# A change to a kernel

A Trainium2 kernel in raw Bass. Each change is traced through the code before it is run; then its result is given, and at the end why.

## The inputs

From the reference program:

~~~python
D_MODEL = 1024
BATCH = 1
SEQ = 256
DEPTH = 2
EPS = 1e-6
A_HEADS = 4
A_DK = 128
A_DV = 128
A_CONV = 4
A_CHUNK = 64
A_W = A_HEADS * A_DK
B_HEADS = 4
B_DK = 128
B_DV = 128
B_CHUNK = 64
B_W = B_HEADS * B_DK
C_PAIRS = ((128, 1), (512, 4), (2048, 16))
C_GROUPS = 3
C_HEADS = 4
C_DH = 128
C_BLOCK = 128
C_W = C_HEADS * C_DH
REL_BUCKETS = 32
REL_MAX_DIST = 2048
D_FF = 2816
N_EXPERTS = 8
TOP_K = 2
D_FF_EXPERT = 3584
IN_SPLITS = (3 * A_W, A_HEADS, A_HEADS, A_HEADS * A_DV,
             B_W, B_W, B_HEADS * B_DV, B_HEADS * B_DV,
             3 * C_GROUPS * C_W,
             3 * D_MODEL)
D_IN = 3 * A_W + 2 * A_HEADS + A_HEADS * A_DV + 2 * B_W + 2 * B_HEADS * B_DV + 3 * C_GROUPS * C_W + 3 * D_MODEL
kernel_name = "hybrid_deltanet_hgrn2_dilated_moe"
_drawn_inputs = setup_inputs
def setup_inputs(seed: int = 0) -> dict:
    key = jax.random.key(seed)
    ks = jax.random.split(key, 26)
    f32 = jnp.float32
    n_dense = (DEPTH + 1) // 2
    n_moe = DEPTH // 2
    def nrm(k, shape, fan_in):
        return jax.random.normal(k, shape, f32) * (fan_in ** -0.5)
    def gain(k, shape):
        return 1.0 + 0.02 * jax.random.normal(k, shape, f32)
    dt = jnp.exp(jax.random.uniform(ks[5], (DEPTH, A_HEADS), f32, math.log(0.001), math.log(0.1)))
    return {
        "x": jax.random.normal(ks[0], (BATCH, SEQ, D_MODEL), f32),
        "w_in": nrm(ks[1], (DEPTH, D_MODEL, D_IN), D_MODEL),
        "norm_mix": gain(ks[2], (DEPTH, D_MODEL)),
        "conv_a": nrm(ks[3], (DEPTH, A_CONV, 3 * A_W), A_CONV),
        "a_log": jnp.log(jax.random.uniform(ks[4], (DEPTH, A_HEADS), f32, 1.0, 16.0)),
        "dt_bias": dt + jnp.log(-jnp.expm1(-dt)),
        "gnorm_a": gain(ks[6], (DEPTH, A_DV)),
        "lb_logits": jax.random.normal(ks[7], (DEPTH, B_W), f32),
        "gnorm_b": gain(ks[8], (DEPTH, B_DV)),
        "qnorm_c": gain(ks[9], (DEPTH, C_GROUPS, C_DH)),
        "knorm_c": gain(ks[10], (DEPTH, C_GROUPS, C_DH)),
        "rel_bias": 0.2 * jax.random.normal(ks[11], (REL_BUCKETS, C_GROUPS * C_HEADS), f32),
        "w_br_a": nrm(ks[12], (DEPTH, A_HEADS * A_DV, D_MODEL), A_HEADS * A_DV),
        "w_br_b": nrm(ks[13], (DEPTH, B_HEADS * B_DV, D_MODEL), B_HEADS * B_DV),
        "w_br_c": nrm(ks[14], (DEPTH, C_W, D_MODEL), C_W),
        "w_out": nrm(ks[15], (DEPTH, D_MODEL, D_MODEL), D_MODEL),
        "norm_ffn": gain(ks[16], (DEPTH, D_MODEL)),
        "ffn_w1": nrm(ks[17], (n_dense, D_MODEL, D_FF), D_MODEL),
        "ffn_w3": nrm(ks[18], (n_dense, D_MODEL, D_FF), D_MODEL),
        "ffn_w2": nrm(ks[19], (n_dense, D_FF, D_MODEL), D_FF),
        "router": nrm(ks[20], (n_moe, D_MODEL, N_EXPERTS), D_MODEL),
        "moe_w1": nrm(ks[21], (n_moe, N_EXPERTS, D_MODEL, D_FF_EXPERT), D_MODEL),
        "moe_w3": nrm(ks[22], (n_moe, N_EXPERTS, D_MODEL, D_FF_EXPERT), D_MODEL),
        "moe_w2": nrm(ks[23], (n_moe, N_EXPERTS, D_FF_EXPERT, D_MODEL), D_FF_EXPERT),
    }
def setup_inputs(seed=0):
    import zlib
    import numpy as np
    out = dict(_drawn_inputs(seed))
    spreads = {}
    factors = {'gnorm_b': 3.368, 'qnorm_c': 8.0, 'knorm_c': 8.0, 'gnorm_a': 3.386, 'rel_bias': 3.654}
    for name, (base, spread) in spreads.items():
        noise = np.random.default_rng([zlib.crc32(name.encode()), seed]).standard_normal(out[name].shape)
        drawn = base * np.exp(spread * noise) if base else spread * noise
        out[name] = __import__('jax').numpy.asarray(drawn.astype(out[name].dtype))
    for name, factor in factors.items():
        out[name] = (out[name] * factor).astype(out[name].dtype)
    return out
~~~

## The kernel

This version passes the check below. Parts that the changes do not touch are left out, as marked.

~~~python
import math
from contextlib import ExitStack, contextmanager
import concourse.bass as bass
import numpy as np
from concourse import mybir
F32 = mybir.dt.float32
F32R = mybir.dt.float32r
I32 = mybir.dt.int32
U32 = mybir.dt.uint32
ALU = mybir.AluOpType
ACT = mybir.ActivationFunctionType
AX = mybir.AxisListType
P = 128
T = 256
TT = T // P
D = 1024
# ... lines 17 to 27 left out
E = 8
FF, FFE = 2816, 3584
SUB = 256
# ... lines 31 to 42 left out
U_GATES, U_C, U_BR, U_OUT, U_FF = 16, 28, 46, 52, 56
U_DENSE = 3 * (FF // SUB)
LAYER_U = (0, U_FF + U_DENSE)
U_END = LAYER_U[1] + U_FF
STEPS_DENSE = FF // SUB
SUBE = 512
STEPS_EXPERT = FFE // SUBE
UNITS_EXPERT = 6 * STEPS_EXPERT
N_ROW_LOADS = 7
EXPERT_R = STEPS_EXPERT
PAIRS = E // 2
SPREAD = E - 1
K_ID, K_LE, K_GT, K_M0, K_MT, K_N = 0, 1, 2, 3, 4, 11
LEVELS = 7
R_CONV, R_LB, R_GA, R_GB, R_QN, R_KN, R_FN, R_N = 0, 96, 104, 106, 108, 114, 120, 128
DIST = 384
def shape_constants():
# ... lines 60 to 64 left out
    masks = np.stack([t.astype(np.float32) for t in tiles], 1)
# ... lines 66 to 78 left out
    return masks, buckets
class Signal:
    def __init__(self, ctx, nc, name, per_layer=1, ahead=0):
        self.sem = ctx.enter_context(nc.semaphore(name))
# ... lines 83 to 85 left out
    def count(self, n):
        return n + self.ahead
class Program:
# ... lines 89 to 99 left out
    def loop(self, eng, trips, steps, rounds=1):
        with eng.Fori(0, trips) as i:
# ... lines 102 to 105 left out
            assert self.n - n == steps, f"{self.n - n} steps in a turn, not {steps}"
            assert self.u - u == 6 * rounds, f"{self.u - u} units in a turn"
            self.turn, self.rounds = turn, r
        self.n, self.u = n + trips * steps, u + trips * 6 * rounds
def build(ctx, nc, dram):
    cursor = nc.sbuf_base + (-nc.sbuf_base) % 128
    def sb(name, shape, dtype=F32, at=None):
        nonlocal cursor
        size = int(np.prod(shape[1:])) * 4
# ... lines 115 to 117 left out
        assert at + size <= nc.sbuf_usable_end, (name, at + size - nc.sbuf_usable_end)
        return nc.alloc_sbuf_tensor_at(name, shape, dtype, offset=at)
# ... lines 120 to 128 left out
    consts = sb("consts", [P, K_N, P])
# ... lines 130 to 142 left out
    ident, le, gt = consts[:, K_ID, :], consts[:, K_LE, :], consts[:, K_GT, :]
# ... lines 144 to 162 left out
    hn = sb("hn", [P, TT, D], at=c0)
# ... lines 164 to 184 left out
    rows = sb("rows", [P, P], at=u0)
# ... lines 186 to 212 left out
    PS = ctx.enter_context(nc.psum_tensor("PS", [P, 8, 512], F32))
# ... lines 214 to 221 left out
    unit_used = signal("unit_used")
    act_step = signal("act_step")
    dve_step = signal("dve_step")
    x_here = [signal(f"x_here{t}") for t in range(TT)]
    first_here = signal("first_here")
    masks_here = signal("masks_here")
    rows_here = signal("rows_here")
# ... lines 229 to 351 left out
    e_rows_here = signal("e_rows_here")
# ... lines 353 to 369 left out
    def wide(ap, n):
        return ap.unsqueeze(2).broadcast_to([P, ap.shape[1], n])
    def over(ap, m):
        return ap.unsqueeze(1).broadcast_to([P, m, ap.shape[1]])
    ones = ones_t[:, :]
# ... lines 375 to 377 left out
    def p_kept(lv, c):
        return c if lv == 1 else 4 * lv - 5 + 2 * c
    block = ctx.enter_context(nc.Block())
    @block.tensor
    def _(pe):
        prog = Program(None)
        for sig in (c_Td, e_done, pickT_done, f_gT):
            pe.sem_inc(sig.sem, sig.ahead)
        def products(out, a_hi, a_lo, b_hi, b_lo, first, last):
            pe.matmul(out, a_hi, b_hi, start=first, stop=False, skip_group_check=True)
            pe.matmul(out, a_hi, b_lo, start=False, stop=False, skip_group_check=True)
            return pe.matmul(out, a_lo, b_hi, start=False, stop=last, skip_group_check=True)
        def unit_ready(k=0):
            pe.wait_ge(hi_made.sem, prog.unit(1 + k))
            pe.wait_ge(lo_made.sem, prog.unit(1 + k))
            return hi[(prog.u + k) % SPLIT], lo[(prog.u + k) % RAW]
# ... lines 394 to 406 stand in the diff
                    turn(1, 2 * j)
                    turn(1, 2 * j + 1).then_inc(turned.sem, 1)
        def input_ready(L, idx, k):
            if k % 2 == 0:
                pe.wait_ge(actT_lo_made.sem, actT_lo_made.at(L, idx + k // 2))
        def group_T(pair, halves=(0, 1), hold=False, first_of=None):
            for half in halves:
                w_hi, w_lo = unit_ready()
                for ct in range(4):
                    if hold and ct == 2:
                        pe.wait_ge(params_kept.sem, 5)
                    out = PS[:, 2 * pair + ct // 2, (ct % 2) * T:(ct % 2 + 1) * T]
                    for k in range(4):
                        a = half * 4 + k
                        if first_of is not None and ct == 0:
                            input_ready(first_of, 0, k)
# ... lines 423 to 438 left out
        def group_part(pair, half, t):
            w_hi, w_lo = unit_ready()
            for k in range(4):
                a = half * 4 + k
                ins = products(PS[:, 2 * pair + t, :],
                               actT_hi[:, a, t * P:(t + 1) * P], actT_lo[:, a, t * P:(t + 1) * P],
                               unit_view(w_hi, 4)[:, k, :], unit_view(w_lo, 4)[:, k, :],
                               first=half == 0 and k == 0, last=half == 1 and k == 3)
            if t == TT - 1:
                unit_over(ins)
        def heads(fn):
            for h in range(H):
                ins = fn(h)
            return ins
        def mm(out, a, b, first=True, last=True):
# ... lines 454 to 463 stand in the diff
        def parameters():
            pe.wait_ge(table_here.sem, 33)
            for g in range(GROUPS):
                ins = pe.matmul(PS[0:H, 1 + g, 0:DIST], table[:, g * H:(g + 1) * H], picks[:, g, :],
                                start=True, stop=True)
# ... lines 469 to 476 stand in the diff
                               actT_hi[:, k, :], actT_lo[:, k, :], first=k == 0, last=k == KT - 1)
            ins.then_inc(n_done.sem, 1)
        def turn_narrow(b, w):
            pe.wait_ge(n_kept.sem, w + 1)
            for t in range(TT):
                ins = pe.transpose(PS[:, b, 8 * t:8 * t + 8], narrow[:, t * P:(t + 1) * P], ident[0:8, 0:8])
# ... lines 483 to 490 stand in the diff
            pe.wait_ge(actT_lo_made.sem, actT_lo_made.at(L, 3))
            pe.wait_ge(ab_split.sem, 2)
            narrow_product(7, L)
            group_T(0, (1,))
            if L == 0:
                pe.wait_ge(params_kept.sem, 5)
            turn_narrow(4, L).then_inc(ab_done.sem, 1)
            group_T(1)
            pe.wait_ge(a_raw.sem, a_raw.at(L, 5))
            group_T(0)
            pe.wait_ge(a_raw.sem, a_raw.at(L, 11))
            group_nat(1)
            pe.wait_ge(ab_read.sem, ab_read.at(L))
            if L == 0:
                pe.wait_ge(masks_here.sem, 16)
            pe.wait_ge(a_g.sem, a_g.at(L))
            mm(PS[:, 4, 0:H], gt, a_s[:, 8, 0:H])
            mm(PS[:, 4, H:2 * H], le, a_s[:, 8, H:2 * H]).then_inc(a_cum.sem, 1)
# ... lines 509 to 516 left out
        def deltanet(L):
# ... lines 518 to 529 left out
            for n, (made, c, src, b) in enumerate(((a_qn, 0, t_x, 4), (a_qn, 1, t_x, 7),
                                                   (a_kn, 0, k_nat, 5), (a_kn, 1, k_nat, 0))):
                pe.wait_ge(made.sem, made.at(L, c))
                heads(lambda h: pe.transpose(PS[:, b, hs(h)], src[:, c, h, :], ident)).then_inc(a_back.sem, 1)
            pe.wait_ge(a_v.sem, a_v.at(L, 1))
            for n, (b, lhs, rhs) in enumerate(((6, le, t_m), (1, le, t_m), (2, gt, t_n), (3, gt, t_n))):
# ... lines 536 to 538 left out
                mm(PS[:, b, :], lhs, rhs[:, n % 2].rearrange("p h j -> p (h j)")).then_inc(a_dec.sem, 1)
            qT, kT = a_act[:, 0:H, :], a_act[:, H:2 * H, :]
            pe.wait_ge(a_T.sem, a_T.at(L, 3))
            for n, (b, c, rhs) in enumerate(((4, 0, kT), (7, 1, kT), (5, 0, qT), (0, 1, qT))):
                heads(lambda h: mm(PS[:, b, hs(h)], kT[:, h, c * P:(c + 1) * P],
# ... lines 544 to 550 left out
            def off_by_x(lv, c):
                pe.wait_ge(a_No.sem, a_No.at(L, 2 * lv - 3 + c if lv > 1 else 0))
                pe.wait_ge(a_X.sem, a_X.at(L, 2 * lv - 3 + c if lv > 1 else 0))
                heads(lambda h: mm(PS[:, 4 + c, hs(h)], t_w[:, c, h, :], t_x[:, c, h, :])).then_inc(a_P.sem, 1)
# ... lines 555 to 557 left out
            for lv in range(1, LEVELS - 1):
                for c in range(TT):
                    pe.wait_ge(a_kept.sem, a_kept.at(L, p_kept(lv, c)))
                    heads(lambda h: mm(PS[:, 6 + c, hs(h)], t_y[:, c, h, :], t_m[:, c, h, :])).then_inc(a_XP.sem, 1)
# ... lines 562 to 565 left out
            for c in range(TT):
                pe.wait_ge(a_kept.sem, a_kept.at(L, p_kept(LEVELS - 1, c)))
                heads(lambda h: mm(PS[:, c, hs(h)], t_m[:, c, h, :], t_y[:, c, h, :])).then_inc(a_XT.sem, 1)
            pe.wait_ge(a_r0.sem, a_r0.at(L))
            pe.wait_ge(a_Y.sem, a_Y.at(L, 1))
            heads(lambda h: mm(PS[:, 4, hs(h)], t_y[:, 0, h, :], t_w[:, 0, h, :])).then_inc(a_vn.sem, 1)
            pe.wait_ge(a_vc.sem, a_vc.at(L, 0))
            pe.wait_ge(a_kg.sem, a_kg.at(L))
            heads(lambda h: mm(PS[:, 5, hs(h)], t_v[:, 0, h, :], t_x[:, 0, h, :])).then_inc(a_S.sem, 1)
            pe.wait_ge(a_attn.sem, a_attn.at(L, 1))
            pe.wait_ge(gate_tanh.sem, gate_tanh.at(L, 2))
            heads(lambda h: mm(PS[:, 2, hs(h)], attn[:, 0, h, :], t_x[:, 0, h, :])).then_inc(a_o.sem, 1)
            pe.wait_ge(a_Sc.sem, a_Sc.at(L))
            heads(lambda h: mm(PS[:, 6, hs(h)], kT[:, h, P:T], t_x[:, 1, h, :])).then_inc(a_kS.sem, 1)
            heads(lambda h: mm(PS[:, 7, hs(h)], qT[:, h, P:T], t_x[:, 1, h, :])).then_inc(a_qS.sem, 1)
# ... lines 581 to 583 left out
            heads(lambda h: mm(PS[:, 4, hs(h)], t_y[:, 1, h, :], t_w[:, 1, h, :])).then_inc(a_vn.sem, 1)
            pe.wait_ge(a_vc.sem, a_vc.at(L, 1))
            heads(lambda h: mm(PS[:, 3, hs(h)], attn[:, 1, h, :], t_m[:, 0, h, :])).then_inc(a_o.sem, 1)
# ... lines 587 to 590 left out
        def turn_output(L, br, src):
            pe.wait_ge(o_made.sem, o_made.at(L, br))
            for h in range(H):
                for t in range(TT):
                    a = src[:, t, h, :] if len(src.shape) == 4 else src[:, t, hs(h)]
# ... lines 596 to 599 left out
        def hgrn(L):
            units = iter([(g, half) for g in range(1, 6) for half in range(2)])
            for n in range(LEVELS + 2):
                pe.wait_ge(b_qk.sem, b_qk.at(L, n))
                if n == LEVELS + 1:
                    pe.wait_ge(g_tanh.sem, g_tanh.at(L, 4))
                    heads(lambda h: mm(PS[:, 0, hs(h)], b_ke[:, h, 0:P], b_qe[:, h, P:T])).then_inc(b_att.sem, 1)
                else:
# ... lines 608 to 611 left out
                    for c in range(TT):
                        for h in range(H):
                            t = slice(c * P, (c + 1) * P)
                            ins = mm(PS[:, pair + c, hs(h)], k[:, h, t], q[:, h, t])
                    ins.then_inc(b_att.sem, 1)
                for _ in range(1 if n else 2):
# ... lines 618 to 622 left out
            for h in range(H):
                mm(PS[:, 4, hs(h)], b_attn[:, 0, h, :], b_i[:, 0, hs(h)])
                mm(PS[:, 5, hs(h)], b_attn[:, 1, h, :], b_i[:, 1, hs(h)], last=False)
                ins = mm(PS[:, 5, hs(h)], b_attn[:, 2, h, :], b_i[:, 0, hs(h)], first=False)
            ins.then_inc(b_od.sem, 1)
        def dilated(L):
            pe.wait_ge(g_tanh.sem, g_tanh.at(L, 5))
            with prog.loop(pe, GROUPS, 0) as g:
                pe.wait_ge(c_nm.sem, c_nm.count(L * 6 + 2 * g))
                group_nat(0)
                group_nat(1)
                def turn_c(j):
                    pe.wait_ge(c_nm.sem, c_nm.count(L * 6 + 2 * g + j + 1))
                    pe.wait_ge(c_Te.sem, c_Te.count(L * 6 + 2 * g + j))
# ... lines 637 to 642 left out
                pe.wait_ge(c_vc.sem, c_vc.count(L * 3 + g))
# ... lines 644 to 648 left out
            def scores(n):
# ... lines 650 to 655 left out
                for g in range(GROUPS):
                    out = PS[:, g // 2, (g % 2) * T:(g % 2) * T + keys]
                    ins = mm(out, c_qT[:, g * H + h, t * P:(t + 1) * P], c_kT[:, g * H + h, 0:keys])
# ... lines 659 to 667 left out
            def values(n):
# ... lines 669 to 675 left out
                for m, (g, s) in enumerate(tiles(n)):
                    ins = mm(PS[:, 2 + n % 2, 0:P], c_pT[:, m * P:(m + 1) * P],
# ... lines 678 to 758 left out
        def route(t, half):
# ... lines 760 to 763 left out
            for k in range(4 * half, 4 * half + 4):
                ins = mm(PS[:, 2 * t, 0:E], xT[:, t, k, :], router_g[:, k, :], first=k == 0, last=k == KT - 1)
# ... lines 766 to 780 left out
        def dense():
            turn_input(fn, 1, 0, 4)
            def up(m, s, first=False):
                pe.wait_ge(f_gm.sem, f_gm.count(m - 1))
# ... lines 785 to 795 left out
            def down(m, s, first=False, last=False):
                pe.wait_ge(f_lo.sem, f_lo.count(m + 1))
# ... lines 798 to 820 left out
        def gather(n):
            pe.wait_ge(norm_made.sem, norm_made.at(1, 5))
            pe.wait_ge(pick_made.sem, 2 * n + 2)
            for k in range(KT):
                for t in range(TT):
                    ins = mm(PS[:, 6 + k // 4, (k % 4) * P:(k % 4 + 1) * P],
# ... lines 827 to 829 left out
        def find_rows(n):
            pe.wait_ge(pick_made.sem, 2 * n + 2)
            for t in range(TT):
                ins = mm(PS[:, 3, T:T + 1], pick[:, t, :], ids[:, t:t + 1], first=t == 0, last=t == TT - 1)
            ins.then_inc(row_done.sem, 1)
        def turn_rows(n):
            pe.wait_ge(e_rows_here.sem, 16 * n)
# ... lines 837 to 841 left out
        def scatter(n):
            pe.wait_ge(pickT_made.sem, n - SPREAD + 1)
            pe.wait_ge(y_lo_made.sem, y_lo_made.count(n - SPREAD + 1))
            for t in range(TT):
                for half in range(2):
                    for part, src in enumerate((y_hi, y_lo)):
                        ins = pe.matmul(PS[:, 4 + 2 * t + half, :], pickT[:, t, :],
                                        src[:, half * 512:(half + 1) * 512], start=part == 0, stop=part == 1)
                ins.then_inc(s_done.sem, 1)
        def scatter_last(n, turn):
            pe.wait_ge(pickT_made.sem, n - SPREAD + 1)
            for half in range(2):
                if half:
                    pe.wait_ge(y_lo_made.sem, y_lo_made.count(n - SPREAD + 1))
                else:
                    pe.wait_ge(y_lo_half.sem, turn + 1)
                for t in range(TT):
                    for part, src in enumerate((y_hi, y_lo)):
                        ins = pe.matmul(PS[:, 4 + 2 * t + half, :], pickT[:, t, :],
                                        src[:, half * 512:(half + 1) * 512], start=part == 0, stop=part == 1)
                    ins.then_inc((s_done if half else s_half).sem, 1)
        def expert(n, s, turn, first, last):
            base = STEPS_DENSE + STEPS_EXPERT * n
# ... lines 865 to 873 left out
            def turn_f(m):
                pe.wait_ge(f_gm.sem, f_gm.count(m + 1))
# ... lines 876 to 878 left out
            def down(m, first=False, last=False, parts=(0, 1), buf=0):
                pe.wait_ge(f_lo.sem, f_lo.count(m + 1))
# ... lines 881 to 898 left out
            pe.wait_ge(e_lo_made.sem, e_lo_made.count(2 * n + 2))
# ... lines 900 to 912 left out
            if turn and not first:
                pe.wait_ge(s_read.sem, s_read.count((n - SPREAD) * 2 - 1))
# ... lines 915 to 923 left out
            with prog.loop(pe, STEPS_EXPERT - 4, 0) as i:
                step(base + 3 + i)
            if not last:
                if turn and not first:
                    pe.wait_ge(s_read.sem, s_read.count((n - SPREAD) * 2))
# ... lines 929 to 932 left out
            m = base + STEPS_EXPERT - 1
# ... lines 934 to 942 left out
        def experts(turn):
            if turn:
                pe.wait_ge(s_read.sem, s_read.count(2))
# ... lines 946 to 957 left out
        def moe():
# ... lines 959 to 965 left out
            mm(PS[:, 1, 0:E], le, r_t[:, 12, 0:E])
            mm(PS[:, 1, E:2 * E], le, r_t[:, 12, E:2 * E], last=False)
            mm(PS[:, 1, E:2 * E], ones, r_t[:, 12, 0:E], first=False)
            mm(PS[:, 1, 2 * E:3 * E], ones, r_t[:, 12, 0:E], last=False)
            mm(PS[:, 1, 2 * E:3 * E], ones, r_t[:, 12, E:2 * E], first=False).then_inc(r_done.sem, 1)
# ... lines 971 to 979 left out
    def _(act):
# ... lines 981 to 984 left out
        def prep(count):
            for _ in range(count):
                slot = prog.u % RAW
                arrived = 16 * (prog.u // RAW + 1)
                act.wait_ge(raw_full[slot].sem, arrived if prog.rounds is None else arrived + prog.rounds * 16)
                if prog.u >= SPLIT:
                    act.wait_ge(unit_used.sem, prog.unit(1 - SPLIT))
                act.activation(hi[prog.u % SPLIT][:, :], raw[slot][:, :], COPY).then_inc(hi_made.sem, 1)
                prog.u += 1
        def used(L, n):
            act.wait_ge(unit_used.sem, LAYER_U[L] + n)
        def rsqrt_of(out, in_, scale, bias_out, sig):
            act.activation(out, in_, LN, bias=eps_t, scale=scale).then_inc(act_step.sem, 1)
            act.wait_ge(act_step.sem, prog.step())
            act.activation(out, out, EXP, bias=bias_out, scale=-0.5).then_inc(sig.sem, 1)
        def load_tables():
            act.preload_act_table_set(LN_EXP_SET)
        def norm_scale(L, phase, t):
# ... lines 1003 to 1009 stand in the diff
            act.wait_ge(act_step.sem, prog.step())
            act.activation(ln, ss, LN, bias=eps_t, scale=1.0 / D).then_inc(act_step.sem, 1)
            act.wait_ge(act_step.sem, prog.step())
            act.activation(r, ln, EXP, scale=-0.5).then_inc(norm_r.sem, 1)
        def load(dst, src, sig):
# ... lines 1015 to 1032 stand in the diff
            act.wait_ge(ab_here.sem, 48)
            act.activation(ab_hi[:, :, :, :], ab[:, 0:DEPTH, :, :], COPY).then_inc(ab_split.sem, 1)
        def parameters():
            act.wait_ge(params_done.sem, 3)
            act.activation(by_dist[:, :, :], PS[0:H, 1:1 + GROUPS, 0:DIST], COPY).then_inc(params_kept.sem, 1)
            for a, z, scale in ((R_CONV, R_LB, 0.5), (R_LB, R_GA, 1.0), (R_GA, R_QN, 0.5), (R_QN, R_N, 1.0)):
                act.activation(small[:, a:z], PS[:, 3, DIST + a:DIST + z], COPY, scale=scale).then_inc(params_kept.sem, 1)
            act.wait_ge(params_kept.sem, 5)
            act.wait_ge(par_here.sem, 32)
            act.activation(a_rate[:, :, :], a_par[:, 0, :, :], EXP).then_inc(lb_e.sem, 1)
        def turn_input(idx, L, b):
            for j in range(4):
                act.wait_ge(turned.sem, turned.at(L, idx + j))
                act.activation(actT_hi[:, 2 * j:2 * j + 2, :].rearrange("p a b -> p (a b)"),
                               PS[:, b + j, :], COPY).then_inc(actT_hi_made.sem, 1)
        def narrow_kept(b, w):
            act.wait_ge(n_done.sem, w + 1)
            act.activation(narrow[:, :], PS[0:8, b, 0:T], COPY).then_inc(n_kept.sem, 1)
        def mixer(L):
            if L:
                prep(2)
                load_tables()
# ... lines 1055 to 1057 left out
            turn_input(0, L, 0 if L else 4)
# ... lines 1059 to 1066 left out
            def conv_in(g):
# ... lines 1068 to 1070 left out
                for b in range(2):
# ... lines 1072 to 1074 left out
                    for n in range(2):
                        col = R_CONV + (L * TAPS + TAPS - 1) * CT + ct + n
# ... lines 1077 to 1113 left out
            load_tables()
# ... lines 1115 to 1117 left out
        def flat(t):
            return t[:, :, :, :].rearrange("p a b c -> p (a b c)") if len(t.shape) == 4 else \
# ... lines 1120 to 1182 left out
        def output_norm(L, br, src, tmp, made):
            load_tables()
            act.wait_ge(made.sem, made.at(L, made.per_layer - 1))
            act.activation(flat(tmp), flat(src), SQ).then_inc(o_sq.sem, 1)
# ... lines 1187 to 1190 left out
        def turn_output(L, br):
            act.wait_ge(o_T.sem, o_T.at(L, 2 * br + 1))
            col = (R_GA, R_GB)[br] + L
# ... lines 1194 to 1224 left out
        def dilated(L):
            act.wait_ge(o_made.sem, o_made.at(L, 1))
            with prog.loop(act, GROUPS, 2) as g:
                u = LAYER_U[L] + U_C + 6 * g
                def square(j):
                    act.wait_ge(unit_used.sem, u + 2 * j + 2)
                    act.wait_ge(c_ss.sem, c_ss.count(L * 6 + 2 * g + j))
                    act.activation(flat(c_sq), bank(2 * j, 2 * j + 1), SQ).then_inc(c_sqd.sem, 1)
                    act.wait_ge(c_ss.sem, c_ss.count(L * 6 + 2 * g + j + 1))
                    rsqrt_of(stat[:, 8:16], stat[:, 0:8], 1.0 / P, zero_t, c_r)
                def turned_c(j):
                    act.wait_ge(c_Td.sem, c_Td.count(L * 6 + 2 * g + j + 1))
                    dst = (c_qT, c_kT)[j]
                    col = (R_QN, R_KN)[j] + L * GROUPS
                    out, src = dst[:, bass.ds(g * H, H), :].rearrange("p a b -> p (a b)"), bank(4, 5)
                    if j == 0:
                        out, src = (ap.rearrange("p (n i) -> p n i", i=P) for ap in (out, src))
                        src = src[:, :, ::-1]
                    act.activation(out, src, COPY, scale=small[:, bass.ds(g + col, 1)]).then_inc(c_Te.sem, 1)
# ... lines 1244 to 1249 left out
                act.wait_ge(unit_used.sem, u + 6)
# ... lines 1251 to 1295 left out
        def dense():
            load_tables()
# ... lines 1298 to 1301 left out
            turn_input(8, 0, 4)
            U = LAYER_U[0] + U_FF
            def half_step(m, s, used, preps=(1, 2)):
                act.wait_ge(unit_used.sem, used)
                act.wait_ge(f_gm.sem, f_gm.count(m - 1))
# ... lines 1307 to 1309 left out
                act.wait_ge(f_gm.sem, f_gm.count(m + 1))
# ... lines 1311 to 1321 left out
        def tokens(n, s):
            for j in range(2):
                act.wait_ge(e_done.sem, e_done.count(2 * n + j + 1))
                act.activation(e_hi[s][:, 4 * j:4 * j + 4, :].rearrange("p a b -> p (a b)"), bank(6 + j),
                               COPY).then_inc(e_hi_made.sem, 1)
        def results(used):
            act.wait_ge(unit_used.sem, used)
            act.activation(y_hi[:, :], bank(4, 5), COPY).then_inc(y_hi_made.sem, 1)
        def results_out(n, used):
            act.wait_ge(unit_used.sem, used)
            act.wait_ge(fn_out.sem, n * 16 + 32)
            act.activation(y_out[:, :], bank(4, 5), COPY).then_inc(y_hi_made.sem, 1)
        def results_last(turn, used):
            act.wait_ge(y_half.sem, turn + 1)
            act.activation(y_hi[:, 0:512], bank(4), COPY).then_inc(y_hi_half.sem, 1)
            act.wait_ge(unit_used.sem, used)
            act.activation(y_hi[:, 512:D], bank(5), COPY).then_inc(y_hi_made.sem, 1)
        def expert(n, s, turn, U, first, last):
            base = STEPS_DENSE + STEPS_EXPERT * n
            def silu(m, used):
                act.wait_ge(unit_used.sem, used)
                act.wait_ge(f_gm.sem, f_gm.count(m))
                act.activation(f_s[0][:, :], PS[:, 0, :], SILU).then_inc(f_silu.sem, 1)
            def high(m, buf=0):
                act.wait_ge(f_gT.sem, f_gT.count(m - STEPS_DENSE + 1))
# ... lines 1347 to 1360 left out
            if turn or last:
                act.wait_ge(pickT_done.sem, pickT_done.count(n - SPREAD + 1))
# ... lines 1363 to 1366 left out
            with prog.loop(act, STEPS_EXPERT - 3, 0) as i:
# ... lines 1368 to 1374 left out
            m = STEPS_EXPERT - 1
            prep(1)
            silu(base + m, U + 6 * m)
            if last:
# ... lines 1379 to 1381 left out
                results_last(turn, U + UNITS_EXPERT)
# ... lines 1383 to 1386 left out
        def experts(turn):
            U = U_END + E * UNITS_EXPERT * turn
# ... lines 1389 to 1391 left out
            with prog.loop(act, PAIRS - 1, 0, rounds=2 * EXPERT_R) as i:
                for s in (1, 0):
                    expert(i * 2 + (n + 2 - s), s, turn, i * (2 * UNITS_EXPERT) + (U + (2 - s) * UNITS_EXPERT), False, False)
            expert(n + E - 1, 1, turn, U + (E - 1) * UNITS_EXPERT, False, True)
        def moe():
            load_tables()
# ... lines 1398 to 1418 left out
    def _(dve):
# ... lines 1420 to 1422 left out
        def prep(count):
            for _ in range(count):
# ... lines 1425 to 1429 left out
        def used(L, n):
            dve.wait_ge(unit_used.sem, LAYER_U[L] + n)
        def flat(t):
            return t[:, :, :, :].rearrange("p a b c -> p (a b c)") if len(t.shape) == 4 else \
                t[:, :, :].rearrange("p a b -> p (a b)")
        def flat8(t):
            return t[:, :, :, :].rearrange("p a b c -> p (a b) c") if len(t.shape) == 4 else \
# ... lines 1437 to 1449 left out
        def norm(L, phase, t):
            src = x
            dst, g = fn if phase else hn, f_gain[:, :]
            if L == 0 and phase == 0:
                g = PS[:, 0:2, :].rearrange("p a b -> p (a b)")
            dve.wait_ge(norm_r.sem, norm_r.at(L, 2 * phase + t))
            dve.wait_ge(*((gain_here.sem, 16 * (2 * L + phase)) if L or phase else (params_done.sem, 1)))
            for c in ((slice(0, D),), (slice(0, D // 2), slice(D // 2, D)))[t]:
                dve.scalar_tensor_tensor(dst[:, t, c], src[:, t, c], stat[:, 4 + t:5 + t], g[:, c],
# ... lines 1459 to 1464 left out
        lbr = small[:, R_LB:R_LB + 2 * H].rearrange("p (l h) -> p l h", l=2)
        def parameters():
            dve.wait_ge(params_kept.sem, 5)
            dve.wait_ge(ab_here.sem, 48)
            tt(router_g[:, :, :], ab[:, 2, :, :], wide(small[:, R_FN:R_FN + KT], E), ALU.mult).then_inc(router_made.sem, 1)
# ... lines 1470 to 1488 left out
        def turn_input(idx, L, b):
            for j in range(4):
                dve.wait_ge(actT_hi_made.sem, actT_hi_made.at(L, idx + j))
                v = slice(2 * j, 2 * j + 2)
                tt(actT_lo[:, v, :].rearrange("p a b -> p (a b)"), bank(b + j),
                   actT_hi[:, v, :].rearrange("p a b -> p (a b)").bitcast(F32),
                   ALU.subtract).then_inc(actT_lo_made.sem, 1)
        def mixer(L):
# ... lines 1497 to 1501 left out
            turn_input(0, L, 0 if L else 4)
# ... lines 1503 to 1513 left out
            def conv(g):
# ... lines 1515 to 1517 left out
                for tap in range(TAPS - 1):
                    for n in range(H):
                        ct = g * H + n
                        col = R_CONV + (L * TAPS + tap) * CT + ct
                        src, w = a_in[:, ct, tap:tap + T], small[:, col:col + 1]
                        ins = dve.scalar_tensor_tensor(a_act[:, ct, :], src, w, a_act[:, ct, :],
# ... lines 1524 to 1606 left out
        def deltanet(L):
            beta, g, r_q, r_k = (a_s[:, n, :] for n in (0, 8, 15, 16))
            for n, (src, k) in enumerate(((t_w, 0), (t_v, 1))):
                dve.wait_ge(a_sq.sem, a_sq.at(L, 2 + k))
                ins = dve.tensor_reduce(a_s[:, 9 + n, :], flat8(src), AX.X, ALU.add)
# ... lines 1612 to 1641 left out
            tt(flat8(t_x), flat8(t_m), over(consts[:, K_M0, :], 8), ALU.mult).then_inc(dve_step.sem, 1)
# ... lines 1643 to 1645 left out
            def off(lv, c):
                tt(t_w[:, c], t_n[:, c], over(consts[:, K_MT + lv, :], H), ALU.mult).then_inc(a_No.sem, 1)
            dve.wait_ge(a_Nc.sem, a_Nc.at(L, 1))
            tt(flat8(t_w), flat8(t_n), over(consts[:, K_MT + 1, :], 8), ALU.mult).then_inc(a_No.sem, 1)
            tt(flat8(t_y), flat8(t_n), over(consts[:, K_MT, :], 8), ALU.mult).then_inc(dve_step.sem, 1)
# ... lines 1651 to 1697 left out
        def output_norm(L, br, src, sq, gate):
# ... lines 1699 to 1701 left out
            tt(flat8(src), flat8(src), wide(a_s[:, 19, :], P), ALU.mult).then_inc(dve_step.sem, 1)
            dve.wait_ge(dve_step.sem, prog.step())
            if br:
                dve.wait_ge(gate_tanh.sem, gate_tanh.at(L, 2))
                by_sigmoid(flat8(src), flat8(gate), flat8(src)).then_inc(o_made.sem, 1)
            else:
                tt(flat8(src), flat8(src), flat8(gate), ALU.mult).then_inc(o_made.sem, 1)
            dve.wait_ge(o_made.sem, o_made.at(L, br))
        def hgrn(L):
# ... lines 1711 to 1723 left out
            def masked(n):
# ... lines 1725 to 1730 left out
                mask = ident if n == 0 else consts[:, K_MT + n - 1, :]
# ... lines 1732 to 1760 left out
        def dilated(L):
            with prog.loop(dve, GROUPS, 0) as g:
                def normed(j):
# ... lines 1764 to 1766 left out
                    dve.wait_ge(c_Td.sem, c_Td.count(L * 6 + 2 * g + j))
# ... lines 1768 to 1853 left out
        def split_output(L, br):
            col = (R_GA, R_GB)[br] + L
# ... lines 1856 to 1868 left out
        def dense():
            turn_input(8, 0, 4)
            prep(2)
            def half_step(m, s, preps=(1, 2)):
                dve.wait_ge(f_silu.sem, m + 1)
                dve.wait_ge(f_lo.sem, f_lo.count(m - 1))
# ... lines 1875 to 1879 left out
                dve.wait_ge(f_gm.sem, f_gm.count(m + 1))
# ... lines 1881 to 1889 left out
            for t in range(TT):
                dve.wait_ge(*((unit_used.sem, LAYER_U[1]) if t else (x_sum.sem, x_sum.at(0, 2))))
                tt(x[:, t, :], x[:, t, :], bank(4 + 2 * t, 5 + 2 * t), ALU.add).then_inc(x_made.sem, 1)
                dve.wait_ge(x_made.sem, x_made.at(0, 4 + t))
        def choose(n, e, turn):
            dve.wait_ge(e_done.sem, e_done.count(2 * n))
            if turn:
                dve.wait_ge(pickT_done.sem, pickT_done.count(n - SPREAD))
# ... lines 1898 to 1910 left out
        def add_to_x(n, e, t):
            dve.wait_ge(s_done.sem, (n - SPREAD) * 2 + t + 1)
# ... lines 1913 to 1915 left out
        def add_last(n, e, turn):
            for half in range(2):
                h = slice(half * 512, (half + 1) * 512)
                for t in range(TT):
                    if half:
                        dve.wait_ge(s_done.sem, (n - SPREAD) * 2 + t + 1)
                    else:
                        dve.wait_ge(s_half.sem, 2 * turn + t + 1)
                    col = slice(e + t * E, e + t * E + 1)
                    dve.scalar_tensor_tensor(x[:, t, h], bank(4 + 2 * t + half), r_t[:, 15, col], x[:, t, h],
                                             ALU.mult, ALU.add).then_inc((s_read if half else x_half).sem, 1)
        def places():
            dve.wait_ge(slots_here.sem, 6)
            pos, base, val, part = (r_t[:, n, :] for n in (14, 16, 17, 18))
            tt(val, pos, base, ALU.add).then_inc(dve_step.sem, 1)
            dve.wait_ge(dve_step.sem, prog.step())
            dve.scalar_tensor_tensor(val, pos, float(P), val, ALU.is_lt, ALU.mult).then_inc(dve_step.sem, 1)
            dve.wait_ge(dve_step.sem, prog.step())
            for k in range(2):
                tt(part, r_t[:, 4 + k, :], val, ALU.mult).then_inc(dve_step.sem, 1)
                dve.wait_ge(dve_step.sem, prog.step())
                dve.tensor_reduce(r_t[:, 19, k * TT:(k + 1) * TT], part.rearrange("p (t e) -> p t e", t=TT),
                                  AX.X, ALU.add).then_inc(dve_step.sem, 1)
# ... lines 1939 to 1945 stand in the diff
                                     ALU.mult, ALU.add).then_inc(dve_step.sem, 1)
            dve.wait_ge(dve_step.sem, prog.step())
        def results_last(n, turn):
            dve.wait_ge(y_hi_half.sem, turn + 1)
            tt(y_lo[:, 0:512], bank(4), y_hi[:, 0:512].bitcast(F32), ALU.subtract).then_inc(y_lo_half.sem, 1)
            dve.wait_ge(y_hi_made.sem, n + 1)
            tt(y_lo[:, 512:D], bank(5), y_hi[:, 512:D].bitcast(F32), ALU.subtract).then_inc(y_lo_made.sem, 1)
        def results(n):
            dve.wait_ge(y_hi_made.sem, n + 1)
            tt(y_lo[:, :], bank(4, 5), y_hi[:, :].bitcast(F32), ALU.subtract).then_inc(y_lo_made.sem, 1)
        def expert(n, e, s, turn, U, first, last):
            base = STEPS_DENSE + STEPS_EXPERT * n
            def multiply(m, used):
                dve.wait_ge(unit_used.sem, used)
                dve.wait_ge(f_silu.sem, m + 1)
                dve.wait_ge(f_gT.sem, f_gT.count(m - STEPS_DENSE))
# ... lines 1962 to 1992 left out
            if last and turn == 0:
                for i in range(STEPS_EXPERT - 4):
# ... lines 1995 to 2000 left out
            else:
                with prog.loop(dve, STEPS_EXPERT - 4, 0) as i:
# ... lines 2003 to 2009 left out
            m = STEPS_EXPERT - 1
            prep(3)
            multiply(base + m, U + 6 * m + 2)
            if last:
# ... lines 2014 to 2016 left out
                if turn == 0:
                    add_back(STEPS_EXPERT - 4)
# ... lines 2019 to 2023 left out
        def experts(turn):
# ... lines 2025 to 2027 left out
            U = U_END + E * UNITS_EXPERT * turn
# ... lines 2029 to 2032 left out
            with prog.loop(dve, PAIRS - 1, 0, rounds=2 * EXPERT_R) as i:
                for s in (1, 0):
                    expert(i * 2 + (n + 2 - s), i * 2 + (2 - s), s, turn,
                           i * (2 * UNITS_EXPERT) + (U + (2 - s) * UNITS_EXPERT), False, False)
            expert(n + E - 1, E - 1, 1, turn, U + (E - 1) * UNITS_EXPERT, False, True)
            add_last(n + E - 1, E - 1, turn)
        def moe():
# ... lines 2040 to 2091 left out
            tt(r8(6), r8(4), wide(r_t[:, 11, 0:2], E), ALU.mult).then_inc(dve_step.sem, 1)
            dve.wait_ge(dve_step.sem, prog.step())
            tt(r8(7), r8(5), wide(r_t[:, 11, 2:4], E), ALU.mult).then_inc(dve_step.sem, 1)
            dve.wait_ge(dve_step.sem, prog.step())
            tt(r16(15), r16(6), r16(7), ALU.add).then_inc(dve_step.sem, 1)
            dve.wait_ge(dve_step.sem, prog.step())
            prep(1)
            experts(0)
            more = second_turn(dve, prog)
            with dve.If(more > 0):
                prep(3)
                dve.wait_ge(s_read.sem, s_read.count(2))
                experts(1)
        mixer(0)
        dense()
        mixer(1)
# ... lines 2108 to 2113 stand in the diff
        pool.wait_ge(hankel_moved.sem, 16)
        pool.dma_start(bias[:, :, :], bass.AP(hankel_dram.tensor, 0, [[1, P], [DIST, GROUPS * H], [1, T]]))\
            .then_inc(hankel_moved.sem, 16)
        for L in range(DEPTH):
            if L:
                pool.wait_ge(norm_made.sem, norm_made.at(L - 1, 5))
                pool.dma_start(f_gain[:, :], dram["norm_mix"][L:L + 1, :].partition_broadcast(P)
                               .rearrange("q o d -> q (o d)")).then_inc(gain_here.sem, 16)
            pool.wait_ge(o_lo_made.sem, o_lo_made.at(L, 3))
            if L:
                pool.wait_ge(gain_here.sem, 16 * 2 * L)
            pool.dma_start(f_gain[:, :], dram["norm_ffn"][L:L + 1, :].partition_broadcast(P)
                           .rearrange("q o d -> q (o d)")).then_inc(gain_here.sem, 16)
        pool.wait_ge(x_made.sem, x_made.at(1, 3))
        pool.iota(slots_i[:, :], pattern=[[1, 2 * P]], base=0, channel_multiplier=0).then_inc(slots_here.sem, 1)
        pool.wait_ge(slots_here.sem, 1)
# ... lines 2130 to 2135 left out
        pool.iota(slots_i[:, 0:TT * E], pattern=[[0, TT], [P, E]], base=-SPREAD * P, channel_multiplier=0)\
            .then_inc(slots_here.sem, 1)
        pool.wait_ge(slots_here.sem, 5)
        pool.tensor_copy(r_t[:, 16, :], slots_i[:, 0:TT * E]).then_inc(slots_here.sem, 1)
        pool.memset(y_out[:, :], 0.0).then_inc(slots_here.sem, 1)
        pool.wait_ge(norm_made.sem, norm_made.at(1, 5))
        pool.dma_start(fn_dram.rearrange("(t p) d -> p t d", p=P), fn[:, :, :]).then_inc(fn_out.sem, 16)
        pool.wait_ge(fn_out.sem, 16)
        pool.wait_ge(slots_here.sem, 7)
        pool.dma_start(y_dram[SPREAD * P:E * P, :], y_out[:, :]).then_inc(fn_out.sem, 16)
        for n in range(1, E):
            pool.wait_ge(row_made.sem, n + 1)
            if n > 1:
                pool.wait_ge(e_done.sem, e_done.count(2 * n))
            pool.indirect_dma_start(e_rows[:, :], None, fn_dram[:, :],
                                    bass.IndirectOffsetOnAxis(ap=row_i[:, 0:1], axis=0)).then_inc(e_rows_here.sem, 16)
            pool.wait_ge(y_hi_made.sem, n)
# ... lines 2153 to 2158 stand in the diff
    def _(sp):
        prog = Program(None)
        def load(dst, src, sig):
            sp.dma_start(dst, src).then_inc(sig.sem, 16)
        def unit(src, k):
            slot = prog.u % RAW
            if prog.u >= RAW:
                sp.wait_ge(unit_used.sem, prog.unit(1 - RAW))
            load(unit_view(raw[slot], k), src, raw_full[slot])
            prog.u += 1
        def rows_of(ap):
            return ap.rearrange("(k p) n -> p k n", p=P)
        def cols(L, c):
            for half in range(2):
                sl = bass.ds(c, 512) if not isinstance(c, int) else slice(c, c + 512)
# ... lines 2174 to 2182 stand in the diff
        load(ab[:, 2, :, :], rows_of(dram["router"][0]), ab_here)
        for n, name in enumerate(("a_log", "dt_bias")):
            load(a_par[:, n, :, :], dram[name].rearrange("(o l) h -> o l h", o=1).partition_broadcast(P)
                 .rearrange("q o l h -> q (o l) h"), par_here)
        load(consts[:, K_ID + 1:K_N, :], dram["masks"][:, K_ID + 1:K_N, :], masks_here)
        def mixer(L):
            for g in range(0 if L else 1, 3):
                cols(L, C_QKV + g * W)
            cols(L, C_AGATE)
            for g in range(4):
                cols(L, C_BQ + g * W)
            with prog.loop(sp, 2, 0) as i:
                for k in range(3):
                    cols(L, i * (3 * 512) + (C_BR + k * 512))
            with prog.loop(sp, GROUPS, 0) as g:
                for j in range(3):
                    cols(L, g * W + (C_CQKV + j * GROUPS * W))
            for k in range(6):
                half = slice(k % 2 * 512, (k % 2 + 1) * 512)
                unit(rows_of(dram["w_br"][k // 2, L, :, half]), 4)
            for half in range(2):
                for k in range(2):
                    unit(rows_of(dram["w_out"][L, k * 512:(k + 1) * 512, half * 512:(half + 1) * 512]), 4)
# ... lines 2206 to 2209 left out
        def dense():
            w1, w3, w2 = (dram[n][0] for n in ("ffn_w1", "ffn_w3", "ffn_w2"))
            def down(c):
                rows = bass.ds(c, SUB) if not isinstance(c, int) else slice(c, c + SUB)
                unit(rows_of(w2[rows, :]), 2)
# ... lines 2215 to 2224 left out
        def experts():
            def of(e):
                return bass.ds(e, 1) if not isinstance(e, int) else slice(e, e + 1)
            def up(e, c):
                for name in ("moe_w1", "moe_w3"):
                    w = dram[name][0, of(e), :, :].rearrange("o r n -> (o r) n")
# ... lines 2231 to 2233 left out
            def down(e, c):
                for part in range(2):
                    at = c + part * SUB
                    rows = bass.ds(at, SUB) if not isinstance(at, int) else slice(at, at + SUB)
                    unit(rows_of(dram["moe_w2"][0, of(e), rows, :].rearrange("o r n -> (o r) n")), 2)
            def steps(e):
                with prog.loop(sp, STEPS_EXPERT - 1, 0) as c:
# ... lines 2241 to 2243 left out
            with prog.loop(sp, E - 1, 0, rounds=EXPERT_R) as e:
                steps(e)
                up(e + 1, 0)
                down(e, (STEPS_EXPERT - 1) * SUBE)
            steps(E - 1)
            down(E - 1, (STEPS_EXPERT - 1) * SUBE)
# ... lines 2250 to 2252 left out
        out = dram["out"][0].rearrange("(t p) d -> p t d", p=P)
        def store(turn):
            sp.wait_ge(x_half.sem, 2 * (turn + 1))
            load(out[:, :, 0:512], x[:, :, 0:512], out_here)
            sp.wait_ge(s_read.sem, s_read.count(2 + 2 * E * turn))
            load(out[:, :, 512:D], x[:, :, 512:D], out_here)
# ... lines 2259 to 2265 left out
_NAMES = ["x", "w_in", "norm_mix", "conv_a", "a_log", "dt_bias", "gnorm_a", "lb_logits", "gnorm_b", "qnorm_c",
          "knorm_c", "rel_bias", "w_out", "norm_ffn", "ffn_w1", "ffn_w3", "ffn_w2", "router", "moe_w1",
          "moe_w3", "moe_w2"]
def kernel(**inputs):
# ... lines 2270 to 2272 left out
    masks, buckets = shape_constants()
    given = {name: np.ascontiguousarray(inputs[name]) for name in _NAMES}
    given["w_br"] = np.stack([np.asarray(inputs[n]) for n in ("w_br_a", "w_br_b", "w_br_c")])
    given["masks"], given["buckets"] = masks, buckets
    dram, arrays = {}, {}
    for name, a in given.items():
        arrays[f"in_{name}"] = a
        dram[name] = nc.dram_tensor(f"in_{name}", a.shape, mybir.dt.from_np(a.dtype), kind="ExternalInput").ap()
    dram["out"] = nc.dram_tensor("out_x", (1, T, D), F32, kind="ExternalOutput").ap()
    with ExitStack() as ctx:
        build(ctx, nc, dram)
    return _run(nc, [arrays], core_ids=[0]).results[0]["out_x"]
~~~

## The check

Each version is built for the chip and then run in the instruction-level simulator with its race detector on. The run must end, and the outputs must be finite and agree with the reference within bounds. A version can fail by a data race, a semaphore race, a deadlock, NaN or inf, wrong values, a read of memory that it has not written, or a refusal by the build. The simulator fills memory that was never written with NaN and refuses most reads of bytes that still belong to an earlier tile.

## Change 1, to the kernel above

~~~diff
--- before.py
+++ after.py
@@ -394,13 +394,14 @@
         def unit_over(ins):
             ins.then_inc(unit_used.sem, 1)
             prog.u += 1
-        def turn_input(tile, phase, L, b):
+        def turn_input(tile, phase, L, b, fill=0):
             def turn(t, k):
                 return pe.transpose(PS[:, b + k // 2, (2 * (k % 2) + t) * P:(2 * (k % 2) + t + 1) * P],
                                     tile[:, t, k * P:(k + 1) * P], ident)
             pe.wait_ge(norm_made.sem, norm_made.at(L, 3 * phase))
             for k in range(KT):
                 turn(0, k)
+            ones_pass(fill)
             for half in range(2):
                 pe.wait_ge(norm_made.sem, norm_made.at(L, 3 * phase + 1 + half))
                 for j in range(2 * half, 2 * half + 2):
@@ -454,10 +455,12 @@
             return pe.matmul(out, a, b, start=first, stop=last)
         def hs(h):
             return slice(h * P, (h + 1) * P)
+        def ones_pass(count):
+            for _ in range(count):
+                mm(PS[:, 3, 0:P], ones, ones)
         pe.wait_ge(tiny_made.sem, 5)
-        for _ in range(22):
-            mm(PS[:, 7, 0:P], ones, ones)
-        pe.wait_ge(first_here.sem, 32)
+        ones_pass(4)
+        pe.wait_ge(first_here.sem, 16)
         for half in range(2):
             ins = mm(PS[:, half, :], ones_t[0:1, :], gain[0:1, half * 512:(half + 1) * 512])
         ins.then_inc(params_done.sem, 1)
@@ -469,8 +472,6 @@
             ins.then_inc(params_done.sem, 1)
             pe.wait_ge(rows_here.sem, 16 * N_ROW_LOADS)
             pe.transpose(PS[:, 3, DIST:DIST + R_N], rows[0:R_N, :], ident[0:R_N, 0:R_N]).then_inc(params_done.sem, 1)
-            for _ in range(8):
-                mm(PS[:, 0, 0:P], ones, ones)
         def narrow_product(b, w):
             for k in range(KT):
                 ins = products(PS[0:8, b, 0:T], ab_hi[:, w, k, :], ab_lo[:, w, k, :],
@@ -483,8 +484,9 @@
             return ins
         def mixer(L):
             if L == 0:
-                pe.wait_ge(first_here.sem, 32)
-            turn_input(hn, 0, L, 0 if L else 4)
+                pe.wait_ge(x_here[1].sem, 32)
+                ones_pass(4)
+            turn_input(hn, 0, L, 0 if L else 4, fill=0 if L else 2)
             if L == 0:
                 parameters()
             group_T(0, (0,), hold=L == 0, first_of=L)
@@ -1003,7 +1005,7 @@
             if L or phase:
                 act.wait_ge(x_made.sem, x_made.at(L, 2 + t) if phase else x_made.at(L - 1, 4 + t))
             else:
-                act.wait_ge(x_here[t].sem, 16)
+                act.wait_ge(x_here[t].sem, 32 if t else 16)
             dst = fn if phase else hn
             ss, ln, r = (stat[:, n + t:n + t + 1] for n in (0, 2, 4))
             act.activation(dst[:, t, :], x[:, t, :], SQ, accum_out=ss).then_inc(act_step.sem, 1)
@@ -1015,18 +1017,8 @@
             act.dma_start(dst, src).then_inc(sig.sem, 16)
         load(picks[:, :, :], dram["buckets"], table_here)
         load(table[0:BUCKETS, :], dram["rel_bias"], table_here)
-        rows_of_small = (
-            (R_CONV, dram["conv_a"].rearrange("l t (c p) -> (l t c) p", p=P)),
-            (R_LB, dram["lb_logits"].rearrange("l (h p) -> (l h) p", p=P)),
-            (R_GA, dram["gnorm_a"]), (R_GB, dram["gnorm_b"]),
-            (R_QN, dram["qnorm_c"].rearrange("l g p -> (l g) p")),
-            (R_KN, dram["knorm_c"].rearrange("l g p -> (l g) p")),
-            (R_FN, dram["norm_ffn"][1:2, :].rearrange("l (k p) -> (l k) p", p=P)))
-        assert len(rows_of_small) == N_ROW_LOADS
-        for r, src in rows_of_small:
-            load(rows[r:r + src.shape[0], :], src, rows_here)
+        load_tables()
         act.wait_ge(tiny_made.sem, 4)
-        load_tables()
         for t in range(TT):
             norm_scale(0, 0, t)
         def split_narrow():
@@ -1939,7 +1931,7 @@
                 dve.wait_ge(dve_step.sem, prog.step())
             dve.tensor_scalar(y_at[:, :], r_t[:, 19, 0:2 * TT], float(SPREAD * P), None, ALU.add).then_inc(row_made.sem, 1)
         def add_back(c):
-            if c == 0:
+            if c == STEPS_EXPERT - 4 - 1:
                 dve.wait_ge(e_rows_here.sem, 16 * (SPREAD + 2 * TT))
             t = c % TT
             dve.scalar_tensor_tensor(x[:, t, :], y_back[:, c, :], r_t[:, 11, c:c + 1], x[:, t, :],
@@ -2108,6 +2100,16 @@
         moe()
     @block.gpsimd
     def _(pool):
+        rows_of_small = (
+            (R_CONV, dram["conv_a"].rearrange("l t (c p) -> (l t c) p", p=P)),
+            (R_LB, dram["lb_logits"].rearrange("l (h p) -> (l h) p", p=P)),
+            (R_GA, dram["gnorm_a"]), (R_GB, dram["gnorm_b"]),
+            (R_QN, dram["qnorm_c"].rearrange("l g p -> (l g) p")),
+            (R_KN, dram["knorm_c"].rearrange("l g p -> (l g) p")),
+            (R_FN, dram["norm_ffn"][1:2, :].rearrange("l (k p) -> (l k) p", p=P)))
+        assert len(rows_of_small) == N_ROW_LOADS
+        for r, src in rows_of_small:
+            pool.dma_start(rows[r:r + src.shape[0], :], src).then_inc(rows_here.sem, 16)
         pool.wait_ge(params_kept.sem, 1)
         pool.dma_start(hankel_dram.rearrange("(g h) z -> h g z", g=GROUPS), by_dist[:, :, :])\
             .then_inc(hankel_moved.sem, 16)
@@ -2153,6 +2155,7 @@
             pool.dma_start(y_dram[(n - 1) * P:n * P, :], y_out[:, :]).then_inc(fn_out.sem, 16)
         pool.wait_ge(fn_out.sem, 32 + 16 * SPREAD)
         for c in range(2 * TT):
+            pool.wait_ge(unit_used.sem, U_END + (E - 1) * UNITS_EXPERT + 8 + 6 * c)
             pool.indirect_dma_start(y_back[:, c, :], None, y_dram[:, :],
                                     bass.IndirectOffsetOnAxis(ap=y_at[:, c:c + 1], axis=0)).then_inc(e_rows_here.sem, 16)
     @block.sync
@@ -2174,9 +2177,9 @@
                 unit(rows_of(dram["w_in"][L, half * 512:(half + 1) * 512, sl]), 4)
         xr = dram["x"][0].rearrange("(t p) d -> t p d", p=P)
         load(gain[0:1, :], dram["norm_mix"][0:1, :], first_here)
-        load(consts[:, K_ID, :], dram["masks"][:, K_ID, :], first_here)
-        for t in range(TT):
-            load(x[:, t, :], xr[t], x_here[t])
+        load(x[:, 0, :], xr[0], x_here[0])
+        load(consts[:, K_ID, :], dram["masks"][:, K_ID, :], x_here[1])
+        load(x[:, 1, :], xr[1], x_here[1])
         cols(0, C_QKV)
         for n in range(DEPTH):
             load(ab[:, n, :, :], rows_of(dram["w_in"][n, :, C_AB:C_AB + 2 * H]), ab_here)
~~~

### Trace

1. Hunks in order.
   - PE `turn_input` gains `fill=0` and calls `ones_pass(fill)` between the `turn(0, k)` transposes and the next `norm_made` wait.
   - PE `ones_pass(count)` writes `PS[:, 3, 0:P]`. It replaces 22 warm-up products in bank 7 with 4 in bank 3, and the `first_here` wait drops from 32 to 16.
   - PE `parameters` loses 8 products into bank 0.
   - PE `mixer(0)` waits `x_here[1]` at 32, not `first_here` at 32, runs `ones_pass(4)` and passes `fill=2`.
   - ACT `norm_scale` waits `x_here[1]` at 32.
   - ACT loses the seven `rows` loads, and `load_tables()` moves above the `tiny_made` wait.
   - DVE `add_back` waits on `e_rows_here` at `c == STEPS_EXPERT - 4 - 1`, not at `c == 0`.
   - Pool issues the seven `rows` loads at its start.
   - Pool waits on `unit_used` before each of the four final gathers into `y_back`.
   - SP counts the identity load on `x_here[1]`, placed between the two `x` loads.

2. `ones_pass` in bank 3: does another engine touch that bank at this time? The first four products follow `pe.wait_ge(tiny_made.sem, 5)`, the same wait that stood before the old warm-up. The gain broadcast goes to banks 0 and 1, which DVE reads through `g = PS[:, 0:2, :]`. `turn_input` at L = 0 has b = 4, so its transposes fill banks 4 to 7. Bank 3 next receives PE's own products, `PS[0:H, 1 + g, 0:DIST]` at g = 2, and the transpose at `DIST`. ACT reads bank 3 only after `act.wait_ge(params_done.sem, 3)`, whose third increment sits on that transpose. The Trainium skill's TensorE page states that MATMULs start and complete in program order, so the earlier filler writes are over by then. Each filler product has start and stop set, as `mm` defaults to, and nothing accumulates onto its columns. This closes.

3. The name `ones_pass` is defined after `turn_input` but called only from `mixer`, which runs later in the trace. The other printed call, `turn_input(fn, 1, 0, 4)`, takes `fill=0` and gets an empty range.

4. `first_here` at 16: the only load left on it is `gain[0:1, :]`, so 16 is its full count. The two products read `ones_t` and `gain`, both covered.

5. `x_here[1]` now carries two loads, identity and `x[:, 1, :]`, 32 in all. The skill's DMA page warns that an intermediate value of a shared semaphore does not say which bytes landed. PE waits 32 and ACT waits `32 if t else 16`, so both printed waits take the total. `x_here[0]` has one load and its wait is 16. PE's first use of `ident` is in `turn_input`, after the wait for 32. The DVE `norm` reads `x` after `norm_r`, which ACT raises after its own wait. This closes.

6. Removed products in bank 0: they carried no increment. The increment for `params_done` hangs on the transpose, which remains. `group_T(0, (0,))` then writes bank 0 after `turn_input` has waited for the last `norm_made` of the phase, so DVE's gain reads of banks 0 and 1 are over. Nothing lost.

7. `rows` loads on Pool: the sources sum to 96 + 8 + 2 + 2 + 6 + 6 + 8 = 128 rows, F32 into F32, plain DMA, legal on that queue. Seven increments of 16 give 112, which is PE's `16 * N_ROW_LOADS`. Could Pool block first? Its first wait, `params_kept` at 1, comes after the loads in its stream, and `params_kept` depends on `params_done` at 3, which needs them. No cycle. Pool writes nothing before, and the later tenants of the bytes at `u0` still follow PE's transpose. `load_tables()` reads no tile, so its move ahead of `tiny_made` is harmless.

8. The gather gates: `U_END + (E - 1) * UNITS_EXPERT + 8 + 6 * c`, with `UNITS_EXPERT` = 42. Counted within the last expert of turn 0, the thresholds are 8, 14, 20 and 26 units for c = 0 to 3. The expert has 42 units, so all are reachable if DVE keeps going.

9. Does DVE's wait for all four gathers stop the units? The wait is for `16 * (SPREAD + 2 * TT)` = 16 * 11 = 176, which includes the c = 3 gather gated at 26 units. `STEPS_EXPERT - 4 - 1` = 2, so the wait stands at `add_back(2)`. PE's loop runs steps `base + 3 + i`, and DVE's tail is `multiply(base + 6, U + 38)`, so DVE's three trips plausibly cover steps up to 5, by which time 26 units are used or nearly so. The loop body is left out, so exact placement is not settled, but no cycle is shown by the printed lines. With the old position, c = 0, the gate at 26 would have come several steps too early, which explains why the wait moved.

10. What orders the reads made before that wait? `add_back(c)` reads `y_back[:, c, :]`, written by Pool's `indirect_dma_start(y_back[:, c, :], ...)`. The only completion signal of that DMA is `e_rows_here`. The body of `for i in range(STEPS_EXPERT - 4)` is left out; after it stands `add_back(STEPS_EXPERT - 4)`, that is c = 3, which leaves c = 0, 1, 2 for the three trips.

11. Could the hidden calls run in an order that puts c = 2 first? The calls are untouched by the diff. In the passing version the sole printed wait is inside `if c == 0`, so c = 0 had to precede every other column for those reads to be ordered. In the new version c = 2 would have to come first. One unchanged call order cannot satisfy both. With c = 0, 1, 2, 3: trip 0 reads `y_back[:, 0, :]` with no wait, trip 1 reads `y_back[:, 1, :]` with no wait, trip 2 waits 176, and c = 3 is covered.

12. Could another edge cover c = 0 and 1? The `unit_used` gates order the issue of each gather after PE's progress; they say nothing about its landing before DVE's read. PE's `turn_rows(n)` waits `16 * n`, at most 112 for n = 7, which covers only the seven token gathers. `fn_out` covers the stores into `y_dram`, not the gathers out of it. So the DMA write of `y_back[:, 0, :]` and DVE's read of it are unordered. The suspicion stands.

13. How does it show? Gather 0 is released after 8 units, while the first trip concerns a step near 18 to 24 units, so the bytes may well have landed in the simulated timing, giving right values. The unordered pair remains on every schedule, and the race detector sees it whatever the timing. A late gather would instead let DVE read old or unwritten bytes, which is the less likely first report.

14. Weighing: the start-up hunks close, with full-count waits on `x_here[1]` and `rows_here` and bank 3 used by PE alone until `params_done`. The one fault is `add_back` for c = 0 and c = 1, which reads gathered rows before any wait on `e_rows_here`. The forecast is a data race in SBUF between the Pool gather into `y_back` and the Vector engine's read; a read of unwritten bytes ranks second.

Verdict before the run: it fails with a data race (chance of passing: 6 in 100).

### Result

The version failed with a data race.

~~~text
RaceCondition: Single-core race (core 0)
READ(y_back_158) without proper synchronization with prior op WRITE(y_back_158) that updates e_rows_here to 128, but this READ only waited on e_rows_here >= 112. The prior op is SDMA packets on SWDGE queue 0 (qPoolDynamic) engines 0,1,2,3,4,5,6,7,8,9,10,11,12,13,14,15 (#28 on engine 0).
Prior Instruction I-17149 :  PL DMACopy out=[dt.float32@y_back_158_set:[[4096, 128], [1, 1024]]] in=[dt.float32@y_dram_set:[[1024, 1024], [1, 1024]], dt.uint32@y_at_159_set:[[4, 128], [1, 1]], R[Pool_last_index_17147]] queue=qPoolDynamic mode=Copy oob_is_err=True cce_op=AluOpType.bypass single_packet=False ant_dge_precooked=False  update:S[e_rows_here]+=16
Current Instruction I-16181 : DVE TensorScalarPtr out=[dt.float32@x_64_set:[[2048, 128], [1, 1024]]] in=[dt.float32@y_back_158_set:[[4096, 128], [1, 1024]], dt.float32@r_t_141_set+176:[[320, 128], [1, 1]], dt.float32@x_64_set:[[2048, 128], [1, 1024]]] op0=AluOpType.mult reverse0=False op1=AluOpType.add reverse1=False apply_transpose=False is_tensor_scalar_addr=False is_scalar_tensor_tensor=True is_tensor_tensor_scan=False negate_second_output=False  update:S[dve_step]++1
~~~

## Trying a fix

Steps 10 to 12 found this. I-17149 is the c = 0 gather, raising `e_rows_here` to 128; I-16181, `add_back(0)`, knows only 112. Each column needs its own wait, and with such waits on the shared semaphore the patch makes each gather follow its predecessor's completion. Waiting for 176 at c = 0 risks deadlock.

~~~diff
--- before.py
+++ after.py
@@ -1932,6 +1932,5 @@
             dve.tensor_scalar(y_at[:, :], r_t[:, 19, 0:2 * TT], float(SPREAD * P), None, ALU.add).then_inc(row_made.sem, 1)
         def add_back(c):
-            if c == STEPS_EXPERT - 4 - 1:
-                dve.wait_ge(e_rows_here.sem, 16 * (SPREAD + 2 * TT))
+            dve.wait_ge(e_rows_here.sem, 16 * (SPREAD + c + 1))
             t = c % TT
             dve.scalar_tensor_tensor(x[:, t, :], y_back[:, c, :], r_t[:, 11, c:c + 1], x[:, t, :],
@@ -2157,4 +2156,5 @@
         for c in range(2 * TT):
             pool.wait_ge(unit_used.sem, U_END + (E - 1) * UNITS_EXPERT + 8 + 6 * c)
+            pool.wait_ge(e_rows_here.sem, 16 * (SPREAD + c))
             pool.indirect_dma_start(y_back[:, c, :], None, y_dram[:, :],
                                     bass.IndirectOffsetOnAxis(ap=y_at[:, c:c + 1], axis=0)).then_inc(e_rows_here.sem, 16)
~~~

The four reads now wait for 128, 144, 160 and 176. Pool waits for 112, 128, 144 and 160 before the matching gathers, so a later gather cannot fill an earlier count. The gates remain at 8, 14, 20 and 26 units. The new risk is a deadlock if a left-out trip calls `add_back` before enough units are used; the likely placement near steps 3 to 6 leaves room. Another hidden race is the smaller risk. Chance of passing: 88 in 100.

The patched version passed the check.

The run confirms that the two waits together pass the simulator's check; the patched version was not run on a chip. The patch cures the fault: each read waits for its own gather, and the gates stay. It gives up overlap among the four final gathers. No run tested either hunk alone. "Each column needs its own wait" says too much: the single wait for 176 before the first read, as in the kernel before the change, also orders all four reads, if the gates let it be reached. That a wait for 176 at c = 0 "risks deadlock", and the placement "near steps 3 to 6", are guesses at left-out lines.

## Why change 1 failed

The rule that decides the case is from the Trainium skill's DMA page: only the full completion count shows that data has landed. In the kernel before the change, the wait for `16 * (SPREAD + 2 * TT)` stood at `c == 0`, by step 11's argument the first call, and so covered all four columns.

A run on a chip could give wrong values (not run): the `unit_used` gate only delays when a gather is issued and nothing makes the read wait for its landing, so stale rows can be added to `x`.

The trace in hindsight. Steps 10 to 12 decided it, and the message bears out their result for c = 0. Step 3 is false where it says that `ones_pass` is called only from `mixer`: the PE body calls `ones_pass(4)` directly after the `tiny_made` wait, and `turn_input`, which `dense` also calls, calls `ones_pass(fill)`. Each of these calls runs after the definition, so its conclusion stands. Steps 9, 10, 11 and 13 rest partly on the left-out loop body; step 9's "plausibly cover steps up to 5" and step 13's "near 18 to 24 units" are guesses. Step 9's "several steps too early" is unsupported: if trip 0 belongs to step 3, which starts at 16 units, the gate at 26 lies in step 4. That this explains why the wait moved is a guess too. The message does not name c = 1, and no run tested that column alone. The patched version keeps the start-up hunks, so the doubts of steps 2 to 7 gave no fault in the simulator.

To carry over. When one wait that covers several DMA results is moved to a later loop index, check that each earlier index still follows some wait for a completion count that covers its DMA; if the waits become per-item on a shared semaphore, check that the increments which a wait does not count are ordered after that wait or after the increments that it counts.
